# A change to a kernel

A Trainium2 kernel in raw Bass. Each change is traced through the code before it is run; then its result is given, and at the end why.

## The inputs

From the reference program:

~~~python
D_MODEL = 1024
BATCH = 1
SEQ = 512
DEPTH = 1
CONV_WIDTH = D_MODEL
CONV_K = 3
HEAD_DIM = 64
N_Q_HEADS = 8
N_KV_HEADS = 2
GQA_GROUP = N_Q_HEADS // N_KV_HEADS
WINDOW = 128
BLOCK = WINDOW
ROPE_THETA = 10000.0
Q_WIDTH = N_Q_HEADS * HEAD_DIM
KV_WIDTH = N_KV_HEADS * HEAD_DIM
D_FF = 2816
FFN_CONV_K = 3
EPS = 1e-5
IN_SIZES = (CONV_WIDTH, CONV_WIDTH, CONV_WIDTH, Q_WIDTH, KV_WIDTH, KV_WIDTH, D_MODEL, D_MODEL)
IN_WIDTH = sum(IN_SIZES)
IN_SPLITS = tuple(int(c) for c in np.cumsum(IN_SIZES)[:-1])
N_SB_HEADS = 8
N_FOX_HEADS = 8
SB_WIDTH = N_SB_HEADS * HEAD_DIM
FOX_WIDTH = N_FOX_HEADS * HEAD_DIM
MIX_WIDTH = SB_WIDTH + FOX_WIDTH
IN_WIDTH_2 = 3 * SB_WIDTH + 3 * FOX_WIDTH + N_FOX_HEADS
BLOCK_Q = 128
N_MOD = 9
EPS_2 = 1e-6
_drawn_inputs = setup_inputs
def setup_inputs(seed=0):
    out = dict(first_inputs(seed))
    for name, value in second_inputs(seed + 1).items():
        if name != "x":
            out[name + "_2"] = value
    return out
def setup_inputs(seed=0):
    import zlib
    import numpy as np
    out = dict(_drawn_inputs(seed))
    spreads = {}
    factors = {'b_attn_out': 4.341,
     'sinks': 5.548,
     'norm_ffn_w': 3.777,
     'ffn_conv_b': 5.4,
     'b_mod_2': 3.639,
     'g_ffn1_2': 6.342,
     'g_mix_2': 4.565,
     'g_q_2': 8.0,
     'g_k_2': 8.0,
     'g_ffn2_2': 7.942}
    for name, (base, spread) in spreads.items():
        noise = np.random.default_rng([zlib.crc32(name.encode()), seed]).standard_normal(out[name].shape)
        drawn = base * np.exp(spread * noise) if base else spread * noise
        out[name] = jnp.asarray(drawn.astype(out[name].dtype))
    for name, factor in factors.items():
        out[name] = (out[name] * factor).astype(out[name].dtype)
    return out
~~~

## The kernel

This version passes the check below. Parts that the changes do not touch are left out, as marked.

~~~python
from contextlib import ExitStack
import numpy as np
import concourse.bass as bass
from concourse import mybir
from concourse.alu_op_type import AluOpType as ALU
ACT = mybir.ActivationFunctionType
F32 = mybir.dt.float32
F32R = mybir.dt.float32r
I32 = mybir.dt.int32
AX_X = mybir.AxisListType.X
P = 128
SEQ = 512
TB = SEQ // P
D_MODEL = 1024
KC = D_MODEL // P
# ... lines 16 to 18 left out
FF_PARTS = (8, 8, 6)
# ... lines 20 to 38 left out
SLOTS = 4
# ... lines 40 to 55 left out
W_N = 2 * P
# ... lines 57 to 75 left out
UNITS = []
U = {}
def stage_units(name, strips):
    U[name] = len(UNITS)
    UNITS.extend(strips)
# ... lines 81 to 86 left out
def ffn_units(name, a, a0, b, b0, down):
    t0 = 0
    for part, tiles in enumerate(FF_PARTS):
        stage_units((name, "up", part), [s for t in range(t0, t0 + tiles) for s in ((a, a0 + t * P, 0, KC), (b, b0 + t * P, 0, KC))])
        stage_units((name, "down", part), [(down, t * P, t0, tiles) for t in range(KC)])
        t0 += tiles
ffn_units(0, "w_ffn_up", 0, "w_ffn_up", D_FF, "w_ffn_down")
ffn_units(1, "w1_gate_2", 0, "w1_up_2", 0, "w1_down_2")
stage_units("gate_f", [("w_in_2", IN2["ff"] + N_FOX - P, 0, KC)])
stage_units("proj", [("w_in_2", IN2[s] + t * P, 0, KC) for names in (("sq", "sk", "sv"), ("fq", "fk", "fv")) for t in range(4) for s in names])
# ... lines 97 to 103 stand in the diff
FIRST_PAIR = {r: min(q for q in range(N_PAIRS) if PAIRS[q][:2] == r) for r in RUNS}
LAST_PAIR = {r: max(q for q in range(N_PAIRS) if PAIRS[q][:2] == r) for r in RUNS}
# ... lines 106 to 111 stand in the diff
    return sum(v < u and v % 2 == u % 2 for v in PLAIN)
def slot_loads(u):
    return sum(v <= u and v % SLOTS == u % SLOTS for v in PLAIN)
def pair_set(q):
    return (q - FIRST_PAIR[PAIRS[q][:2]]) % 2
# ... lines 117 to 123 left out
def nth_half(q, h):
    if h == 0:
        return 2 * q + (q in FIRST_PAIR.values())
    return 2 * q + (2 if q in LAST_PAIR.values() else 3)
def nth_product(q, n):
    first = FIRST_PAIR[PAIRS[q][:2]]
# ... lines 130 to 136 left out
DOWN_SLOT = {f: U[f, "down", 0] % SLOTS for f in (1, 2)}
assert all(U[f, "down", p] % SLOTS == DOWN_SLOT[f] for f in (1, 2) for p in range(3))
class Entries:
    def __init__(self, f):
        def at(n, half):
            return (DOWN_SLOT[f] + n) % SLOTS * 2 + half
        self.s1, self.s3 = at(1, 0), at(1, 1)
        self.w11, self.w12 = at(0, 0), at(0, 1)
        self.s2, self.s2_raw = at(2, 0), at(2, 1)
# ... lines 146 to 151 stand in the diff
SWAP_AT = {SLOTS: 0} | {SLOTS + n + 1: n for n in range(1, 5)}
THIRD = [U[n] + 2 for n in ((0, "up", 0), (1, "up", 0), "gate_f", (2, "up", 0))]
MOD_AT = {}
for _u in range(U["mix_out"] + 2, U[0, "down", 2]):
    _m = sum(map(len, MOD_AT.values()))
    MOD_AT[_u] = list(range(_m, min(_m + (2 if 0 <= _u - U[0, "down", 0] < KC else 1), MOD_CHUNKS)))
# ... lines 158 to 162 left out
for _f in range(3):
    for _p in range(3):
        Y_FILL[_f, _p] = 16 + _f * FF_TILES + sum(FF_PARTS[:_p])
# ... lines 166 to 186 left out
def f32(t):
    return t.bitcast(F32)
def two_blocks(nc, d, out):
    ctx = ExitStack()
    with ctx:
# ... lines 192 to 195 left out
        st_hi, st_raw, st_lo, st_sum = ([None, None] for _ in range(4))
# ... lines 197 to 207 left out
        w_hi = [sb(f"w_hi{n}", [P, KC, P], F32R) for n in range(SLOTS)]
        with ExitStack() as r0:
            w_raw = [sb(f"w_raw{n}", [P, KC, P], F32, r0) for n in range(SLOTS)]
        with ExitStack() as r0:
            w_lo = [sb(f"w_lo{n}", [P, KC, P], F32R, r0) for n in range(SLOTS)]
# ... lines 213 to 310 left out
        raw_in = [sem(f"raw_in{n}") for n in range(SLOTS)]
        hi_cut, lo_cut, unit_done = sem("hi_cut"), sem("lo_cut"), sem("unit_done")
# ... lines 313 to 364 left out
        def entries(t, first, n=1):
# ... lines 366 to 369 left out
        def vcol(name, k=0):
            return vec[:, VEC[name] + k:VEC[name] + k + 1]
        def bank(b):
# ... lines 373 to 378 stand in the diff
            return w.rearrange("(k p) n -> p k n", p=P)[:, k0:k0 + n_k, c:c + P]
        def tri(banks, j):
            return ps[:, banks[TRI_BANK[j]], TRI_COL[j]:TRI_COL[j] + TRI_N[j]]
# ... lines 382 to 431 left out
                e.dma_start(vec_rows[r:r + n, t, :], flat.rearrange("(r p) -> r p", p=P)).then_inc(vec_landed[t], 16)
        def sync(e):
            x_tok = d["x"][0].rearrange("(t p) n -> p t n", p=P)
# ... lines 435 to 441 stand in the diff
                e.wait_ge(bank_read[u % 2], banks_read(u) + 1)
                for r in range(0, P, 32):
                    e.dma_start(swapped[r:r + 32, n, :], src[r ^ 32:(r ^ 32) + 32, :]).then_inc(swap_landed[n], 16)
# ... lines 445 to 458 left out
            def load_gate(q):
                n = pair_set(q)
                if q - 2 >= FIRST_PAIR[PAIRS[q][:2]] or n == 0 and q > 0:
                    before = q - 2 if q - 2 >= FIRST_PAIR[PAIRS[q][:2]] else q - 1
                    e.wait_ge(blocks_summed, 2 * before + 2)
                    e.wait_ge(strips_summed, 2 * before + 2)
                    e.wait_ge(part_lo, nth_lo(before, "a"))
                    if before == q - 1:
                        e.wait_ge(product_done, nth_product(before, 3))
                name, c, _, _ = UNITS[PAIR_UNIT[q]]
                e.dma_start(entries(st_raw[n], spot(q).w11, 2).rearrange("p (k n) -> p k n", n=P), strip(PAIR_UNIT[q])).then_inc(gate_in[n], 16)
            def load_up_top(q):
                n = pair_set(q)
                if q - 2 >= FIRST_PAIR[PAIRS[q][:2]]:
                    e.wait_ge(product_done, nth_product(q - 2, 7))
                e.dma_start(st_raw[n][:, spot(q).s3, :, :], strip(PAIR_UNIT[q] + 1)[:, 0:KH, :]).then_inc(up_in[n], 16)
            def load_up_bottom(q):
                n = pair_set(q)
                if q - 2 >= FIRST_PAIR[PAIRS[q][:2]]:
                    e.wait_ge(product_done, nth_product(q - 2, 4))
                e.dma_start(st_raw[n][:, spot(q).w22, :, :], strip(PAIR_UNIT[q] + 1)[:, KH:KC, :]).then_inc(up_in[n], 16)
            def load_pairs(run):
                first, last = FIRST_PAIR[run], LAST_PAIR[run]
                if run == RUNS[0]:
                    e.wait_ge(mod_taken, MOD_CHUNKS)
# ... lines 484 to 492 stand in the diff
                for q in range(first + 2, last + 1):
                    load_up_top(q)
                    if q < last:
                        load_gate(q + 1)
                    load_up_bottom(q)
            for u in range(SLOTS, N_UNITS):
                for run in RUNS:
                    if u == PAIR_UNIT[FIRST_PAIR[run]]:
                        load_pairs(run)
                if u in IN_PAIR:
                    continue
                slot_before = max(v for v in PLAIN if v < u and v % SLOTS == u % SLOTS)
                e.wait_ge(unit_done, units_before(slot_before) + 1)
                if slot_before < u - SLOTS:
                    q = max(q for q in range(N_PAIRS) if PAIR_UNIT[q] < u) - 1
                    e.wait_ge(blocks_summed, 2 * q + 2)
                    if (u - DOWN_SLOT[PAIRS[q][0]]) % SLOTS < 2:
# ... lines 510 to 512 left out
                if U["w_o"] + SLOTS < u < U["w_o"] + SLOTS + OPEN_STRIPS:
                    e.wait_ge(raw_in[(u - 1) % SLOTS], 16 * slot_loads(u - 1))
# ... lines 515 to 530 left out
        def scalar(e):
            own = [0]
            def after_own(ins):
                ins.then_inc(act_own, 1)
                own[0] += 1
                e.wait_ge(act_own, own[0])
            cut = [0]
            def cut_hi(u):
                if u not in PLAIN or u < cut[0]:
                    return
                assert units_before(u) == units_before(cut[0])
# ... lines 542 to 548 stand in the diff
                    after_own(e.activation(rstd[:, half(h)], total_bank(h), ACT.Ln, bias=EPS_COL[EPS_OF[which]], scale=1.0 / D_MODEL))
                    e.activation(rstd[:, half(h)], rstd[:, half(h)], ACT.Exp, scale=-0.5).then_inc(rstd_set, 1)
            def norm(which, first_unit, groups=0):
# ... lines 552 to 555 left out
                if first_unit:
                    e.wait_ge(unit_done, units_before(first_unit))
# ... lines 558 to 573 left out
            def part_t(f, m):
                e.wait_ge(t_set, 4 * (f - 1) + SUM_ORDER.index(m) + 1)
                if (f, m) == (1, 0):
                    e.wait_ge(mod_turned, sum(MOD_BANKS))
                e.activation(t_hi[:, m, :, :], t_raw[:, m, :, :], ACT.Copy).then_inc(t_hi_set, 1)
            def residual(u0, which=None):
# ... lines 580 to 585 stand in the diff
                        e.wait_ge(bank_read[u % 2], banks_read(u) + 1)
                        e.activation(t_b[c % 2][:, :], x[:, c, :], ACT.Square).then_inc(squared, 1)
                    elif which:
# ... lines 589 to 605 left out
            def first_hi(h, c):
# ... lines 607 to 609 left out
                e.activation(u_hi[:, c, half(h)], half_bank(h, c), ACT.Copy, scale=GAIN["mix"](c)).then_inc(half_hi if h == 0 else u_hi_set, 1)
# ... lines 611 to 624 left out
            for n, c in enumerate(QKV):
                u = U["qkv"] + n
                cut_hi(u + 2)
                e.wait_ge(unit_done, units_before(u) + 1)
# ... lines 629 to 631 left out
                e.activation(dst, ubank(u), ACT.Identity, bias=vcol("b_in", IN1["q"] // P + c)).then_inc(bank_read[u % 2], 1)
                if n < 4:
                    for v in (2 * n, 2 * n + 1):
                        e.wait_ge(x_turned, v + 1)
                        e.activation(x[:, v, :], bank(2 + v % 2), ACT.Copy).then_inc(x_set, 1)
                if n == 2:
                    e.wait_ge(first_in, 16)
                    e.wait_ge(v_turned, 1)
                    e.activation(v1[:, :, :], bank(6).rearrange("p (t n) -> p t n", n=P), ACT.Copy).then_inc(v_set, 1)
# ... lines 641 to 645 left out
            def stage_heads(n, q_src, k_src, v_src):
                e.activation(q_hi2, q_src, ACT.Copy, scale=SCALE).then_inc(q_hi_set, 1)
                e.activation(k_hi2, k_src, ACT.Copy).then_inc(q_hi_set, 1)
                if v_src is not None:
                    stage_values(v_src)
            def stage_values(v_src):
                for h in range(2):
                    cols = slice(HEAD_DIM * h, HEAD_DIM * (h + 1))
                    e.activation(v_hi[:, :, h, cols], v_src(h), ACT.Copy).then_inc(v_hi_set, 1)
# ... lines 655 to 661 left out
            def win_cut(n):
                e.wait_ge(w_turned, n + 1)
                for b, at, w in win_pieces(n):
                    e.activation(w_p_hi[:, at:at + w], ps[:, b, 0:w], ACT.Copy).then_inc(p_hi_set, 1)
            e.wait_ge(row_landed, 32)
            for r in range(4):
                for j in range(2):
                    t = 2 * r + j
                    for s, sec in enumerate(("cc", "cx", "cb", "gc")):
# ... lines 671 to 685 left out
                        if step == 5:
                            for h in range(2):
                                e.wait_ge(w_valued, 2 * r + h + 1)
                                e.activation(q1[own_rows(h), r, :], bank(O_BANKS[h])[own_rows(1 - h)], ACT.Copy).then_inc(w_low, 1)
                        cut_hi(u + 2)
                        if sec == "cc":
                            e.wait_ge(unit_done, units_before(u) + 1)
                            e.wait_ge(y_lo_set, max(0, t - 1))
                            e.activation(t_b[j][:, :], ubank(u), ACT.Identity, bias=vcol("b_in", IN1["cc"] // P + t)).then_inc(bank_read[u % 2], 1)
                        elif sec == "cb":
                            e.wait_ge(bank_read[u % 2], banks_read(u) + 1)
                            e.activation(y_hi[:, t, :], t_b[j][:, :], ACT.Copy).then_inc(y_hi_set, 1)
                        elif sec == "gc":
                            e.wait_ge(unit_done, units_before(u) + 1)
                            e.activation(g_conv[:, t, :], ubank(u), ACT.Sigmoid, bias=vcol("b_in", IN1["gc"] // P + t)).then_inc(bank_read[u % 2], 1)
            for c in range(KC // 2):
# ... lines 702 to 705 left out
                e.activation(o_hi[:, c, :], q1[:, c, :], ACT.Copy).then_inc(o_hi_set, 1)
            for c in range(KC):
                cut_hi(U["conv_out"] + c + 2)
            for t in range(KC):
                u = U["merge"] + 2 * t
                cut_hi(u + 2)
                e.wait_ge(unit_done, units_before(u) + 1)
                if t >= 2:
                    e.wait_ge(y_lo_set, Y_FILL["merge"] + t - 1)
                e.activation(t_b[t % 2][:, :], ubank(u), ACT.Sigmoid, bias=vcol("b_in", IN1["ga"] // P + t)).then_inc(bank_read[u % 2], 1)
                cut_hi(u + 3)
                e.wait_ge(hidden_set, t + 1)
                e.activation(y_hi[:, t, :], t_b[t % 2][:, :], ACT.Copy).then_inc(y_hi_set, 1)
            residual(U["mix_out"], "ffn0")
            def part_gate(q):
                n = pair_set(q)
                e.wait_ge(gate_in[n], 16 * pair_loads(q))
                e.activation(entries(st_hi[n], spot(q).w11, 2), entries(st_raw[n], spot(q).w11, 2), ACT.Copy).then_inc(part_hi, 1)
            def part_sums(q):
                n = pair_set(q)
                e.wait_ge(strips_summed, 2 * q + 1)
                e.wait_ge(strips_summed, 2 * q + 2)
                e.activation(entries(st_hi[n], spot(q).s1, 2), entries(st_raw[n], spot(q).s1, 2), ACT.Copy).then_inc(part_hi, 1)
            def part_second(q):
                n = pair_set(q)
                e.wait_ge(blocks_summed, 2 * q + 1)
                e.activation(entries(st_hi[n], spot(q).s2), entries(st_sum[n], spot(q).s2_raw), ACT.Copy).then_inc(part_hi, 1)
            def part_last(q):
                n = pair_set(q)
                e.wait_ge(blocks_summed, 2 * q + 2)
                e.activation(entries(st_hi[n], spot(q).w22, 2), entries(st_raw[n], spot(q).w22, 2), ACT.Copy).then_inc(part_hi, 1)
            def beside_plain(f, part, t):
                if (f, part) in TOKEN_RUNS and t == 1:
# ... lines 739 to 748 stand in the diff
            def finish(q):
                e.wait_ge(pair_hidden, q + 1)
                e.activation(y_hi[:, PAIRS[q][2], :], pair_tile(q)[:, :], ACT.Copy).then_inc(y_hi_set, 1)
            def keep_sum(q):
# ... lines 753 to 755 left out
                e.activation(t_sb(q), pair_bank(q, 0), ACT.Copy).then_inc(kept, 1)
            def pairs(f, part):
                first, last = FIRST_PAIR[f, part], LAST_PAIR[f, part]
                for q in range(first, last + 1):
                    if q > first:
                        part_sums(q)
                        part_second(q)
# ... lines 763 to 765 left out
                    e.activation(q1_sb, pair_bank(q, 0), ACT.Copy).then_inc(kept, 1)
                    part_last(q)
                    tokens = (f, part) in TOKEN_RUNS and q == first
# ... lines 769 to 790 left out
                    e.activation(q1_sb, pair_bank(q, 2), ACT.Copy).then_inc(kept, 1)
                second_silu(last)
                finish(last)
            def ffn(f, last=None):
                for part, tiles in enumerate(FF_PARTS):
                    u0 = U[f, "up", part]
                    y0 = Y_FILL[f, part]
                    for t in range(PLAIN_TILES[f][part] if f else tiles):
# ... lines 799 to 802 left out
                        e.wait_ge(unit_done, units_before(u) + 1)
                        e.wait_ge(y_lo_set, y0 + t - 1)
                        if f == 0:
                            e.activation(t_a[j][:, 2:2 + SEQ], ubank(u), ACT.Copy).then_inc(bank_read[u % 2], 1)
                            e.wait_ge(hidden_pre, KC + g + 1)
                            e.activation(t_b[j][:, :], t_b[j][:, :], ACT.Silu).then_inc(hidden_act, 1)
                        else:
# ... lines 810 to 812 left out
                            e.activation(t_b[j][:, :], ubank(u), ACT.Silu).then_inc(bank_read[u % 2], 1)
# ... lines 814 to 817 left out
                        e.activation(y_hi[:, t, :], t_b[j][:, :], ACT.Copy).then_inc(y_hi_set, 1)
# ... lines 819 to 836 left out
            def stage_q(q_src, n0):
                e.activation(q_hi2, q_src, ACT.Copy, scale=SCALE).then_inc(st_q_hi, 1)
            def stage_k(k_src):
                e.activation(k_hi2, k_src, ACT.Copy).then_inc(st_q_hi, 1)
            def take_v(i):
                u = p0 + 3 * i + 2
                e.wait_ge(unit_done, units_before(u) + 1)
                if i:
                    e.wait_ge(pv_turned, i)
                e.activation(v_t, ubank(u), ACT.Copy).then_inc(proj_v, 1)
            def stage_v(i):
                u = p0 + 3 * i + 2
                e.wait_ge(pv_turned, i + 1)
                for h in range(2):
                    cols = slice(HEAD_DIM * h, HEAD_DIM * (h + 1))
                    e.activation(v_hi[:, :, h, cols], ubank(u).rearrange("p (t n) -> p t n", n=P)[:, :, cols], ACT.Copy).then_inc(st_v_hi, 1)
# ... lines 853 to 873 left out
            def fox_cut(i, n):
                e.wait_ge(fx_turned, 2 * (i - N_SB) + n + 1)
                for b, at, w in packed(slot_banks(i, n)):
                    e.activation(p_hi[n][:, at:at + w], ps[:, b, 0:w], ACT.Copy).then_inc(pt_hi, 1)
# ... lines 878 to 898 left out
            def take_q(i):
                u = p0 + 3 * i
                e.wait_ge(unit_done, units_before(u) + 1)
                e.activation(fq[:, :], ubank(u), ACT.Copy).then_inc(bank_read[u % 2], 1)
            def take_low(i):
                for n in range(2):
                    e.wait_ge(at_valued, 2 * i + n + 1)
                    e.activation(pair_out(i)[own_rows(n)], value_bank(i, n)[own_rows(1 - n)], ACT.Copy).then_inc(low_out, 1)
            def fill_head(c):
                e.wait_ge(second_out, c + 1)
                e.activation(head_hi(c), pair_out(c), ACT.Copy).then_inc(u_hi_set, 1)
            u = U["gate_f"]
            cut_hi(p0 + 2)
            e.wait_ge(unit_done, units_before(u) + 1)
            stage_q(ubank(p0), 0)
            e.wait_ge(u_lo_set, (FILL["mix2"] + 1) * KC)
            e.wait_ge(unit_done, units_before(u) + 2)
            e.activation(t_b[0][:, :], ubank(u), ACT.Copy).then_inc(bank_read[u % 2], 1)
            e.wait_ge(unit_done, units_before(p0) + 2)
# ... lines 918 to 929 left out
            e.activation(nf[:, :], bank(5), ACT.Copy, scale=-1.0).then_inc(nf_set, 1)
            for i in range(N_SB):
# ... lines 932 to 937 left out
                if i + 1 < N_SB:
                    e.wait_ge(unit_done, units_before(u) + 1)
# ... lines 940 to 945 left out
                if i + 1 < N_SB:
                    e.wait_ge(unit_done, units_before(u) + 2)
# ... lines 948 to 996 left out
            u0 = U[2, "down", 2]
            for c in range(KC + 1):
                if c < KC:
                    cut_hi(u0 + c + 2)
                for h in range(2 if c == KC else 1 if c else 0):
                    cols = half(h) if c == KC else slice(0, SEQ)
                    e.wait_ge(out_turned, c + h)
                    e.activation(out_sb[:, c - 1, cols], bank(out_bank(c - 1, h))[:, cols], ACT.Copy).then_inc(out_copied, 1)
        def vector(e):
            own = [0]
            def after_own(ins):
                ins.then_inc(dve_own, 1)
                own[0] += 1
                e.wait_ge(dve_own, own[0])
            cut = [0]
            def cut_lo(u):
                if u not in PLAIN or u < cut[0]:
                    return
                assert units_before(u) == units_before(cut[0])
                cut[0] = u + 1
                n_k = UNITS[u][3]
                e.wait_ge(hi_cut, units_before(u) + 1)
                if u == U["gate_f"]:
# ... lines 1020 to 1026 stand in the diff
                if which == "ffn1":
                    if c == 0:
                        e.tensor_scalar(ssum_b[:, :], t_b[0][:, :], w2e[:, 0:1], None, ALU.mult).then_inc(summed_b, 1)
# ... lines 1030 to 1040 left out
            def norm(which, first_unit):
                f = FILL[which]
                n0 = SQ[which] * N_NORM
                def low(c, cols=slice(0, SEQ), ready=None):
# ... lines 1045 to 1048 left out
                    dst, src, hi = u_lo[:, c, cols], scaled_tile(c)[:, cols], f32(u_hi[:, c, cols])
# ... lines 1050 to 1076 left out
            def token_sum(f, m):
                b11, b12 = (u_top[:, :, half(h)] for h in range(2))
                b21, b22 = (u_bottom[:, :, half(h)] for h in range(2))
                e.wait_ge(dve_own, own[0])
# ... lines 1081 to 1093 left out
            def token_low(f, m):
                e.wait_ge(t_hi_set, 4 * (f - 1) + m + 1)
                e.tensor_tensor(t_lo[:, m, :, :], t_raw[:, m, :, :], f32(t_hi[:, m, :, :]), ALU.subtract).then_inc(t_lo_set, 1)
            def residual(u0, gain=None, which=None):
                for c in range(KC):
# ... lines 1099 to 1105 left out
                    if u < N_UNITS - 1:
                        e.wait_ge(unit_done, units_before(u) + 1)
                    if u0 == U[1, "down", 0]:
                        e.wait_ge(x_final, c + 1)
                    halves = [half(0), half(1)] if c == KC - 1 and (which or u0 == U[2, "down", 2]) else [slice(0, SEQ)]
                    for cols in halves:
                        src = ubank(u)
                        if u == N_UNITS - 1:
                            h = halves.index(cols)
                            src = last_bank(h)
                            e.wait_ge((last_half, unit_done)[h], (1, units_before(N_UNITS))[h])
# ... lines 1117 to 1121 left out
                    if which == "ffn1" and 0 <= c - 2 < MOD_BANKS[3]:
                        mod_sum(3, c - 2)
                    if which and c < KC - 1:
# ... lines 1125 to 1130 stand in the diff
                if u0 == U[0, "down", 1]:
                    for k in range(MOD_BANKS[1]):
                        mod_sum(1, k)
                    mod_finish(0)
                    mod_finish(1)
                if u0 == U[1, "down", 0]:
# ... lines 1137 to 1197 left out
            def first_lo(h, c):
                e.wait_ge(half_hi if h == 0 else u_hi_set, c + 1)
                e.scalar_tensor_tensor(out=u_lo[:, c, half(h)], in0=half_bank(h, c), scalar=GAIN["mix"](c), in1=f32(u_hi[:, c, half(h)]),
                                       op0=ALU.mult, op1=ALU.subtract).then_inc(half_lo if h == 0 else u_lo_set, 1)
# ... lines 1202 to 1253 left out
            def stage_heads(n, q_src, k_src, v_src):
                e.wait_ge(q_hi_set, 2 * n + 1)
                e.scalar_tensor_tensor(out=q_lo2, in0=q_src, scalar=SCALE, in1=f32(q_hi2), op0=ALU.mult, op1=ALU.subtract).then_inc(q_lo_set, 1)
                e.wait_ge(q_hi_set, 2 * n + 2)
                e.tensor_tensor(k_lo2, k_src, f32(k_hi2), ALU.subtract).then_inc(q_lo_set, 1)
                if v_src is not None:
                    stage_values(n, v_src)
            def stage_values(n, v_src):
                for h in range(2):
                    cols = slice(HEAD_DIM * h, HEAD_DIM * (h + 1))
                    e.wait_ge(v_hi_set, 2 * n + h + 1)
                    e.tensor_tensor(v_hi[:, :, h, own_rows(1 - h)], v_src(h), f32(v_hi[:, :, h, cols]), ALU.subtract).then_inc(v_lo_set, 1)
# ... lines 1266 to 1280 left out
            def cut_banks(pieces, n0):
                for i, (b, at, w) in enumerate(pieces):
                    e.wait_ge(p_hi_set, n0 + i + 1)
                    e.tensor_tensor(w_p_lo[:, at:at + w], ps[:, b, 0:w], f32(w_p_hi[:, at:at + w]), ALU.subtract).then_inc(p_lo_set, 1)
            e.wait_ge(row_landed, 32)
            for r in range(4):
                for j in range(2):
                    t = 2 * r + j
                    for s, sec in enumerate(("cc", "cx", "cb", "gc")):
# ... lines 1290 to 1315 left out
                        if sec == "cx":
                            e.wait_ge(unit_done, units_before(u) + 1)
# ... lines 1318 to 1322 left out
                        elif sec == "cb":
                            e.wait_ge(unit_done, units_before(u) + 1)
# ... lines 1325 to 1328 left out
                            e.tensor_tensor(y_lo[:, t, :], y, f32(y_hi[:, t, :]), ALU.subtract).then_inc(y_lo_set, 1)
            for c in range(KC // 2):
                e.wait_ge(o_hi_set, c + 1)
                e.tensor_tensor(o_lo[:, c, :], q1[:, c, :], f32(o_hi[:, c, :]), ALU.subtract).then_inc(o_lo_set, 1)
            for c in range(KC):
                u = U["conv_out"] + c
                cut_lo(u + 2)
                e.wait_ge(unit_done, units_before(u) + 1)
                e.wait_ge(bank_read[(U["conv"] + 31) % 2], banks_read(U["conv"] + 31) + 1)
                e.tensor_tensor(g_conv[:, c, :], g_conv[:, c, :], ubank(u), ALU.mult).then_inc(bank_read[u % 2], 1)
            for t in range(KC):
# ... lines 1340 to 1343 left out
                e.wait_ge(unit_done, units_before(u) + 2)
# ... lines 1345 to 1350 left out
                e.tensor_tensor(y_lo[:, t, :], t_b[j][:, :], f32(y_hi[:, t, :]), ALU.subtract).then_inc(y_lo_set, 1)
# ... lines 1352 to 1354 left out
            def low_part(q, kind, out_, raw, hi):
                e.wait_ge(part_hi, nth_hi(q, kind))
                e.tensor_tensor(out_, raw, f32(hi), ALU.subtract).then_inc(part_lo, 1)
            def part_gate(q):
                n = pair_set(q)
                low_part(q, "a", entries(st_lo[n], spot(q).low11, 2), entries(st_raw[n], spot(q).w11, 2), entries(st_hi[n], spot(q).w11, 2))
            def part_second(q):
                n = pair_set(q)
                e.wait_ge(blocks_summed, 2 * q + 2)
                low_part(q, "b", entries(st_hi[n], spot(q).s2_raw), entries(st_sum[n], spot(q).s2_raw), entries(st_hi[n], spot(q).s2))
            def part_sums(q):
                n = pair_set(q)
                low_part(q, "c", entries(st_lo[n], spot(q).s1, 2), entries(st_raw[n], spot(q).s1, 2), entries(st_hi[n], spot(q).s1, 2))
            def part_last(q):
                n = pair_set(q)
                low_part(q, "d", entries(st_lo[n], spot(q).w22, 2), entries(st_raw[n], spot(q).w22, 2), entries(st_hi[n], spot(q).w22, 2))
            def add_strips(q):
                n = pair_set(q)
                w = st_raw[n]
                e.wait_ge(up_in[n], 32 * pair_loads(q))
                e.wait_ge(gate_in[n], 16 * pair_loads(q))
                e.tensor_tensor(entries(w, spot(q).s1), entries(w, spot(q).s3), entries(w, spot(q).w22), ALU.add).then_inc(strips_summed, 1)
                e.wait_ge(strips_summed, 2 * q + 1)
                e.tensor_tensor(entries(w, spot(q).s3), entries(w, spot(q).s3), entries(w, spot(q).w11), ALU.add).then_inc(strips_summed, 1)
                e.tensor_tensor(entries(st_sum[n], spot(q).s2_raw), entries(w, spot(q).s1), entries(w, spot(q).w11), ALU.add).then_inc(blocks_summed, 1)
            def add_last(q):
                n = pair_set(q)
                e.wait_ge(blocks_summed, 2 * q + 1)
                if q > 1:
                    e.wait_ge(product_done, nth_product(q - 2, 3))
                e.tensor_tensor(entries(st_raw[n], spot(q).s4), entries(st_sum[n], spot(q).s2_raw), entries(st_raw[n], spot(q).w12), ALU.add).then_inc(blocks_summed, 1)
            def beside_plain(f, part, t):
# ... lines 1387 to 1403 stand in the diff
                    token_sum(f, 2)
            def behind_plain(f, part, t):
                if (f, part) == (0, 2) and t > 2:
                    for k in range(2 * t - 6, 2 * t - 4):
                        mod_sum(2, k)
                if (f, part) not in TOKEN_RUNS:
# ... lines 1410 to 1417 left out
            def pairs(f, part):
                first, last = FIRST_PAIR[f, part], LAST_PAIR[f, part]
                for q in range(first, last + 2):
                    before, ahead = q > first, q <= last
                    last_sums = (f, part) in TOKEN_RUNS and q == first
# ... lines 1423 to 1476 left out
            def low_hidden(q):
                t = PAIRS[q][2]
                e.wait_ge(y_hi_set, pair_y(q))
                e.tensor_tensor(y_lo[:, t, :], pair_tile(q)[:, :], f32(y_hi[:, t, :]), ALU.subtract).then_inc(y_lo_set, 1)
            def ffn(f, gain=None, last=None, final=False):
                for part, tiles in enumerate(FF_PARTS):
                    u0 = U[f, "up", part]
                    y0 = Y_FILL[f, part]
                    for t in range(PLAIN_TILES[f][part] if f else tiles):
# ... lines 1486 to 1498 left out
                        e.wait_ge(unit_done, units_before(u) + 2)
# ... lines 1500 to 1503 left out
                        e.tensor_tensor(t_b[j][:, :], t_b[j][:, :], ubank(u + 1), ALU.mult).then_inc(bank_read[(u + 1) % 2], 1)
                        within_plain(f, part, t)
                        e.wait_ge(y_hi_set, y0 + t + 1)
                        e.tensor_tensor(y_lo[:, t, :], t_b[j][:, :], f32(y_hi[:, t, :]), ALU.subtract).then_inc(y_lo_set, 1)
# ... lines 1508 to 1588 left out
            def square_low(t, c):
                e.wait_ge(head_sq, 2 * t + c + 1)
                e.tensor_tensor(sq_lo[c][:, :], t_b[c][:, :], f32(sq_hi[c][:, :]), ALU.subtract).then_inc(head_low, 1)
# ... lines 1592 to 1600 left out
            def fill_head(pos):
                e.wait_ge(u_hi_set, FILL["heads"] * KC + pos + 1)
                e.tensor_tensor(head_lo(pos), pair_out(pos), f32(head_hi(pos)), ALU.subtract).then_inc(u_lo_set, 1)
            cut_lo(p0 + 2)
            stage_q(ubank(p0), 0).then_inc(bank_read[p0 % 2], 1)
            stage_k(ubank(p0 + 1), 1).then_inc(bank_read[(p0 + 1) % 2], 1)
# ... lines 1607 to 1611 left out
            e.scalar_tensor_tensor(out=fl, in0=fa, scalar=0.0, in1=fe, op0=ALU.min, op1=ALU.subtract).then_inc(f_exp, 1)
# ... lines 1613 to 1619 left out
            for i in range(N_SB):
# ... lines 1621 to 1628 left out
                if not last:
                    stage_q(ubank(u), staged(i)).then_inc(bank_read[u % 2], 1)
# ... lines 1631 to 1634 left out
                else:
                    stage_k(ubank(u + 1), staged(i) + 1).then_inc(bank_read[(u + 1) % 2], 1)
# ... lines 1637 to 1681 left out
        def gpsimd(e):
# ... lines 1683 to 1692 left out
            e.wait_ge(unit_done, units_before(U["gate_f"]))
# ... lines 1694 to 1708 left out
            for n, at in enumerate((32, HEAD_DIM + 32)):
                rows = slice(at, at + N_FOX)
                e.wait_ge(aux_set, n + 1)
                e.tensor_tensor(gates[rows, :], nf[rows, :], f32(gates[rows, :]), ALU.subtract).then_inc(aux_set, 1)
        def tensor(e):
# ... lines 1714 to 1717 left out
            def three(out_, left, right, start, stop, skip=False):
                mm(out_, left[0], right[0], start, skip, skip=skip and not start)
                mm(out_, left[0], right[1], False, skip, skip=skip)
# ... lines 1721 to 1727 stand in the diff
                elif u >= 2 and u not in THIRD:
                    e.wait_ge(bank_read[u % 2], banks_read(u))
                for k in range(n_k):
                    if within and k == within[0]:
# ... lines 1732 to 1738 stand in the diff
                    mm(ps[:, b, 0:2 * P], ones_r[:, :], mask_win[:, :], True, True)
            def unit_pair(u, acts, ready):
                for v in (u, u + 1):
                    e.wait_ge(lo_cut, units_before(v) + 1)
                    if v >= 2:
                        e.wait_ge(bank_read[v % 2], banks_read(v))
                for k in range(KC):
                    e.wait_ge(u_hi_set, ready + k + 1)
                    for v in (u, u + 1):
                        c = v % SLOTS
                        mm(ubank(v), w_hi[c][:, k, :], acts(k)[0], k == 0, False)
                        mm(ubank(v), w_lo[c][:, k, :], acts(k)[0], False, False)
                    e.wait_ge(u_lo_set, ready + k + 1)
                    for v in (u, u + 1):
                        ins = mm(ubank(v), w_hi[v % SLOTS][:, k, :], acts(k)[1], False, k == KC - 1)
                        if k == KC - 1:
                            ins.then_inc(unit_done, 1)
            def gate_trio(u, ready):
                for v in (u, u + 1, u + 2):
                    e.wait_ge(lo_cut, units_before(v) + 1)
# ... lines 1759 to 1761 left out
                for k in range(KC):
                    last = k == KC - 1
                    e.wait_ge(u_hi_set, ready + k + 1)
                    for n in (1, 0, 2):
# ... lines 1766 to 1768 left out
                        if last:
                            e.wait_ge(u_lo_set, ready + k + 1)
                            mm(ubank(u + n), w[n][:, k, :], u_lo[:, k, :], False, True).then_inc(unit_done, 1)
# ... lines 1772 to 1796 left out
            def half_strip(u, h, k):
                if k == 0 and h == 0:
                    e.wait_ge(lo_cut, units_before(u) + 1)
                e.wait_ge(half_lo if h == 0 else u_lo_set, k + 1)
                ins = three(ubank(u)[:, half(h)], (w_hi[u][:, k, :], w_lo[u][:, k, :]), (u_hi[:, k, half(h)], u_lo[:, k, half(h)]), k == 0, k == KC - 1)
                if k == KC - 1 and h == 1:
                    ins.then_inc(unit_done, 1)
# ... lines 1804 to 1869 left out
            def win_scores(r):
# ... lines 1871 to 1877 left out
                for b in range(TB):
                    bs, ks = slice(b * P, (b + 1) * P), slice(max(b - 1, 0) * P, (b + 1) * P)
                    own = regs[b] if b else [reg[:, P:W_N] for reg in regs[b]]
# ... lines 1881 to 1931 left out
            def fourth_product(q):
                hi, lo = st_hi[pair_set(q)], st_lo[pair_set(q)]
# ... lines 1934 to 1937 left out
            def third_product(q):
                hi, lo = st_hi[pair_set(q)], st_lo[pair_set(q)]
# ... lines 1940 to 1944 left out
            def pairs(f, part):
# ... lines 1946 to 1948 left out
                for q in range(first, last + 1):
                    hi, lo = st_hi[pair_set(q)], st_lo[pair_set(q)]
# ... lines 1951 to 2170 left out
            def last_unit(u):
                c, n_k = u % SLOTS, UNITS[u][3]
# ... lines 2173 to 2181 left out
            u0 = U[2, "down", 2]
# ... lines 2183 to 2208 left out
~~~

## The check

Each version is built for the chip and then run in the instruction-level simulator with its race detector on. The run must end, and the outputs must be finite and agree with the reference within bounds. A version can fail by a data race, a semaphore race, a deadlock, NaN or inf, wrong values, a read of memory that it has not written, or a refusal by the build. The simulator fills memory that was never written with NaN and refuses most reads of bytes that still belong to an earlier tile.

## Change 1, to the kernel above

~~~diff
--- before.py
+++ after.py
@@ -97,7 +97,7 @@
 stage_units("w_o", [("w_o_2", t * P, 0, KC) for t in range(KC)])
 ffn_units(2, "w2_gate_2", 0, "w2_up_2", 0, "w2_down_2")
 N_UNITS = len(UNITS)
-PLAIN_TILES = {1: (3, 1, 1), 2: (3, 1, 1)}
+PLAIN_TILES = {1: (3, 0, 0), 2: (3, 0, 0)}
 RUNS = [(f, p) for f in (1, 2) for p in range(3) if PLAIN_TILES[f][p] < FF_PARTS[p]]
 PAIRS = [(f, p, t) for f, p in RUNS for t in range(PLAIN_TILES[f][p], FF_PARTS[p])]
 N_PAIRS = len(PAIRS)
@@ -106,6 +106,7 @@
 PAIR_UNIT = [U[f, "up", p] + 2 * t for f, p, t in PAIRS]
 IN_PAIR = {u + n for u in PAIR_UNIT for n in range(2)}
 PLAIN = [u for u in range(N_UNITS) if u not in IN_PAIR]
+HOSTED = {U[f, "down", p] + c for f, p in RUNS if (FF_PARTS[p] - PLAIN_TILES[f][p]) % 2 == 0 for c in range(SLOTS)}
 def units_before(u):
     return sum(v < u for v in PLAIN)
 def banks_read(u):
@@ -146,6 +147,7 @@
         self.low11, self.low12 = at(2, 0), at(2, 1)
         self.w22, self.s4 = at(3, 0), at(3, 1)
 ENTRIES = {f: Entries(f) for f in (1, 2)}
+BEFORE_RUN = {U[f, "down", p - 1]: (f, p) for f, p in RUNS if PLAIN_TILES[f][p] == 0}
 KH = KC // 2
 SUM_ORDER = (0, 1, 3, 2)
 TOKEN_RUNS = [run for run in RUNS if run[1] == 0]
@@ -373,6 +375,17 @@
             return ps[:, b, :]
         def ubank(u):
             return ps[:, {U["w_o"] + 2: 3, U["w_o"] + 3: LATE_BANK, **dict.fromkeys(THIRD, AUX)}.get(u, u % 2), :]
+        def strip_tile(u, own, host):
+            if u not in HOSTED:
+                return own[u % SLOTS]
+            n = u % SLOTS
+            return host[0][:, 2 * n:2 * n + 2, :, :].rearrange("p a k n -> p (a k) n")
+        def raw_tile(u):
+            return strip_tile(u, w_raw, st_raw)
+        def hi_tile(u):
+            return strip_tile(u, w_hi, st_hi)
+        def lo_tile(u):
+            return strip_tile(u, w_lo, st_lo)
         def strip(u):
             name, c, k0, n_k = UNITS[u]
             w = d[name] if len(d[name].shape) == 2 else d[name][0]
@@ -435,7 +448,7 @@
             def load_x(tb):
                 e.dma_start(x_in[:, tb, :], x_tok[:, tb, :]).then_inc(x_landed[tb], 16)
             def load_strip(u):
-                e.dma_start(w_raw[u % SLOTS][:, 0:UNITS[u][3], :], strip(u)).then_inc(raw_in[u % SLOTS], 16)
+                e.dma_start(raw_tile(u)[:, 0:UNITS[u][3], :], strip(u)).then_inc(raw_in[u % SLOTS], 16)
             def swap_halves(n):
                 u = U["qkv"] + (n + 1 if n else 0)
                 src = q1[:, n - 1, :] if n else k1[:, 0, :]
@@ -484,9 +497,13 @@
                 load_gate(first)
                 load_up_top(first)
                 load_up_bottom(first)
-                e.wait_ge(unit_done, units_before(PAIR_UNIT[first] - 1))
-                load_gate(first + 1)
-                e.wait_ge(unit_done, units_before(PAIR_UNIT[first]))
+                if PLAIN_TILES[run[0]][run[1]]:
+                    e.wait_ge(unit_done, units_before(PAIR_UNIT[first] - 1))
+                    load_gate(first + 1)
+                    e.wait_ge(unit_done, units_before(PAIR_UNIT[first]))
+                else:
+                    e.wait_ge(unit_done, units_before(PAIR_UNIT[first]))
+                    load_gate(first + 1)
                 load_up_top(first + 1)
                 load_up_bottom(first + 1)
                 load_gate(first + 2)
@@ -542,7 +559,7 @@
                 cut[0] = u + 1
                 n_k = UNITS[u][3]
                 e.wait_ge(raw_in[u % SLOTS], 16 * slot_loads(u))
-                e.activation(w_hi[u % SLOTS][:, 0:n_k, :], w_raw[u % SLOTS][:, 0:n_k, :], ACT.Copy).then_inc(hi_cut, 1)
+                e.activation(hi_tile(u)[:, 0:n_k, :], raw_tile(u)[:, 0:n_k, :], ACT.Copy).then_inc(hi_cut, 1)
             def root(which):
                 for h in range(2):
                     e.wait_ge(total_done, 2 * SQ[which] + h + 1)
@@ -580,6 +597,8 @@
                 for c in range(KC):
                     u = u0 + c
                     cut_hi(u + 2)
+                    if c == KC - 3 and u0 in BEFORE_RUN:
+                        prepare_run(*BEFORE_RUN[u0])
                     if which and c >= 2:
                         e.wait_ge(summed, SQ[which] * N_SUM + c - 1)
                     if which and c < KC - 1:
@@ -739,10 +758,12 @@
                     part_t(f, 0)
                     part_t(f, 1)
                 if (f, part) in RUNS and t == PLAIN_TILES[f][part] - 1:
-                    first = FIRST_PAIR[f, part]
-                    part_gate(first)
-                    part_sums(first)
-                    part_second(first)
+                    prepare_run(f, part)
+            def prepare_run(f, part):
+                first = FIRST_PAIR[f, part]
+                part_gate(first)
+                part_sums(first)
+                part_second(first)
             def second_silu(q):
                 e.wait_ge(gates_set, nth_half(q, 1))
                 e.activation(pair_tile(q)[:, half(1)], pair_tile(q)[:, half(1)], ACT.Silu).then_inc(hidden_act, 1)
@@ -1020,7 +1041,7 @@
                     w = w_hi[u % SLOTS]
                     e.tensor_tensor(w[:, :, 0:N_FOX], w_raw[u % SLOTS][:, :, P - N_FOX:P], f32(w[:, :, P - N_FOX:P]), ALU.subtract).then_inc(lo_cut, 1)
                     return
-                e.tensor_tensor(w_lo[u % SLOTS][:, 0:n_k, :], w_raw[u % SLOTS][:, 0:n_k, :], f32(w_hi[u % SLOTS][:, 0:n_k, :]), ALU.subtract).then_inc(lo_cut, 1)
+                e.tensor_tensor(lo_tile(u)[:, 0:n_k, :], raw_tile(u)[:, 0:n_k, :], f32(hi_tile(u)[:, 0:n_k, :]), ALU.subtract).then_inc(lo_cut, 1)
             def add_square(which, c):
                 n = SQ[which] * N_SUM + c
                 e.wait_ge(squared, SQ[which] * N_SQ + c + 1)
@@ -1125,6 +1146,8 @@
                         add_square(which, c)
                     for m in MOD_AT.get(u, ()):
                         mod_chunk(m)
+                    if c == KC - 3 and u0 in BEFORE_RUN:
+                        prepare_run(*BEFORE_RUN[u0])
                     if u0 == U[0, "down", 1] and c in (2, 3, 4):
                         for k in range(2 * c - 4, min(2 * c - 2, MOD_BANKS[0])):
                             mod_sum(0, k)
@@ -1387,17 +1410,17 @@
                 if (f, part) not in RUNS or t < PLAIN_TILES[f][part] - 1:
                     return
                 first = FIRST_PAIR[f, part]
-                if (f, part) in TOKEN_RUNS:
-                    part_gate(first)
-                    add_strips(first)
-                    add_last(first)
-                    part_second(first)
-                else:
-                    add_strips(first)
-                    add_last(first)
-                    part_gate(first)
-                    part_second(first)
-                    part_sums(first)
+                part_gate(first)
+                add_strips(first)
+                add_last(first)
+                part_second(first)
+            def prepare_run(f, part):
+                first = FIRST_PAIR[f, part]
+                add_strips(first)
+                add_last(first)
+                part_gate(first)
+                part_second(first)
+                part_sums(first)
             def within_plain(f, part, t):
                 if (f, part) in TOKEN_RUNS and t == 2:
                     part_sums(FIRST_PAIR[f, part])
@@ -1721,7 +1744,7 @@
                 return mm(out_, left[1], right[0], False, stop or skip, skip=skip)
             def unit(u, acts, ready=None, within=None):
                 n_k = UNITS[u][3]
-                c = u % SLOTS
+                hi, lo = hi_tile(u), lo_tile(u)
                 e.wait_ge(lo_cut, units_before(u) + 1)
                 if u == U["w_o"] + OPEN_STRIPS:
                     e.wait_ge(p_cut, cuts_before(N_STEPS - 1) + 3)
@@ -1732,7 +1755,7 @@
                         within[1]()
                     if ready:
                         e.wait_ge(ready[0], ready[1] + k + 1)
-                    ins = three(ubank(u), (w_hi[c][:, k, :], w_lo[c][:, k, :]), acts(k), k == 0, k == n_k - 1)
+                    ins = three(ubank(u), (hi[:, k, :], lo[:, k, :]), acts(k), k == 0, k == n_k - 1)
                 ins.then_inc(unit_done, 1)
             def keep_busy(n, b=2):
                 for _ in range(n):
~~~

### Trace

1. Hunks in order.
- `PLAIN_TILES` becomes (3, 0, 0) for f = 1, 2.
- `HOSTED` names the first four down units of each run with an even number of pairs.
- `BEFORE_RUN` maps the preceding down group to a run without plain tiles.
- `strip_tile`, `raw_tile`, `hi_tile` and `lo_tile` send a hosted unit to entries 2n, 2n+1 of `st_raw[0]`, `st_hi[0]`, `st_lo[0]`.
- `load_strip` uses `raw_tile`.
- `load_pairs` orders `load_gate(first + 1)` after a fuller `unit_done` wait.
- `cut_hi` uses the tiles.
- The scalar residual calls `prepare_run` at c = 5, and scalar `prepare_run` is split out.
- `cut_lo` uses the tiles.
- The vector residual calls `prepare_run` at c = 5, and vector `beside_plain` splits.
- `unit` takes its weights from the tiles.

2. Counts. `FF_PARTS` is (8, 8, 6), so the runs of one f have 5, 8 and 6 pairs; before, they had 5, 7 and 5. `pair_set` counts from the run's first pair. With 5 pairs the last is in set 0 and the second to last in set 1. With 8 or 6 the last is in set 1 and the second to last in set 0. `HOSTED` is therefore the units c = 0..3 of down parts 1 and 2.

3. Which set overlies the plain tiles? `load_gate(first)` takes set 0 with no wait for plain units of its own run, while `load_gate(first + 1)`, in set 1, waits on `unit_done`. So set 1 is the one sharing space with `w_raw`, `w_hi`, `w_lo`; the allocations are left out. With an even run the last pair still holds set 1 when the down loads begin, and set 0 is the free one, which agrees with `host[0]`.

4. Loading hosted down+c, c = 0..3, part 1. `slot_before` is the old down+4+c: the 16 up units are not plain, and the asserted equal `DOWN_SLOT` matches the residue. The wait on its `unit_done` is long met. Since `slot_before < u - SLOTS`, q is the second to last pair, in set 0, and `blocks_summed` must reach 2q+2. The further waits for that q are in left-out lines; they name the same relative pair, which is now in the hosted set just as it used to be in the plain set.

5. Loading down+4..7, in the `w` tiles and so possibly over set 1. `slot_before = u - 4` is hosted, so only its `unit_done` is awaited. Could the last pair still read set 1? The down units need that pair's hidden tile as an operand, and the Trainium skill states that matmuls start and complete in program order. Completion of down+0 therefore implies that the last pair's products are finished. Its scalar and vector cuts fed those products. The overwrite is ordered.

6. Next run's first pair into set 0. `load_pairs` is reached after the load of down+7 has been issued, and that load waited for `units_before(down+3) + 1`. All four hosted units have then finished on the PE, and their raw tiles had been read by both cuts before that. So `load_gate(first)`, `load_up_top(first)` and `load_up_bottom(first)` overwrite dead bytes. `before = q - 1` is the run's last pair, later than the set-0 pair, so those waits remain sufficient. `part_gate` waits `gate_in[0]`, so its write to `st_hi[0]` also follows; the vector writes to `st_lo[0]` wait on `part_hi`.

7. Second pair into set 1. In the new branch the wait is `units_before(PAIR_UNIT[first])`, which counts all eight preceding down units. Every `w` tile is finished before `load_gate(first + 1)`. The old form, `PAIR_UNIT[first] - 1`, would have counted only seven of them; the branch avoids that.

8. Does `prepare_run` at c = 5 deadlock? Scalar calls `cut_hi(down+7)` first, then waits `gate_in`. The load chain needs down+7 issued, hence down+3 done, and nothing later from scalar. Scalar `part_sums` needs `strips_summed` from vector at its c = 5, after unit down+5; scalar cut down+5 at its c = 3. Vector has consumed the banks through down+5 by then. If vector's `cut_lo(down+7)` sat later, `add_strips` still would not depend on down+7. `load_gate(first + 1)` waits for down+7, but `prepare_run` needs only the first pair, loaded earlier on the queue. No cycle.

9. Order within `prepare_run`. Scalar increments `part_hi` in order a, c, b; vector does strips, last, a, b, c. These are the orders of the former non-token branches, so the `nth_hi` and `nth_lo` ordinals keep their meaning. `add_last` waits `product_done` of q-2, the second to last pair of the previous run, finished before any down unit. `blocks_summed` advances 2q+1, 2q+2 in the vector queue.

10. `raw_in` counts. `slot_loads(u)` runs over `PLAIN` and includes hosted units; each still increments `raw_in[u % SLOTS]`. A second load of a slot waits for the earlier unit to be done, so two increments of 16 cannot mix.

11. Operands. `host[0][:, 2n:2n+2, :, :]` flattens two entries of KH = 4 into KC = 8 by 128. `load_up_top` indexes `st_raw` as four dimensions, which agrees. Part 2 takes 0:6 of it. The dtype pairs match, F32 raw and F32R high, if `st_hi` and `st_lo` are as their use shows. Is entry slot 0 of `st_lo[0]` backed? No printed pair line uses it, and its allocation is left out.

12. Other users of a hosted unit's weights. `unit` is switched. `last_unit` still sets `c = u % SLOTS`; its visible partner is unit N_UNITS - 1, down+7, not hosted. `unit_pair`, `gate_trio` and `half_strip` serve projections. `cut_hi(u + 2)` at c = 6, 7 now names pair units and returns. The assert on `units_before` holds because the next plain unit follows with no count gap.

13. PSUM and `y`. `banks_read` runs over `PLAIN`, and each dropped tile took one unit of each parity, so parity is kept. `y_hi` tile 0 of the new part is written only after its pair's products, behind all earlier down matmuls on the PE. The waits at the head of the tensor `pairs` and the definition of `pair_tile` are left out. `prepare_run` is a closure defined before any residual listed in `BEFORE_RUN` runs.

14. Forecast. No printed line produces a failure. The riskiest access is the reuse of set 0, first by the hosted strips and then by the next run; the second is closed by the down+7 load's wait on down+3. What stays open is what else lies in set 0's memory during the last down group. A pass is more likely than a race.

Verdict before the run: it passes the check (chance of passing: 69 in 100).

### Result

The version passed the check.

## Why change 1 passed

A near version failed with a data race:

~~~text
RaceCondition: Single-core race (core 0)
WRITE(st_raw1) without proper synchronization with prior op WRITE(w_raw1) that updates raw_in1 to 608, but this WRITE only waited on raw_in1 >= 592. Both are SDMA packets (numbered per (queue, engine) ring, over the whole run, in the order their producers registered them): prior is packets on HWDGE queue of SP (qSPDynamicHW) engines 0,1,2,3,4,5,6,7,8,9,10,11,12,13,14,15 (#278 on engine 0); current is packets on HWDGE queue of SP (qSPDynamicHW) engines 0,1,2,3,4,5,6,7,8,9,10,11,12,13,14,15 (#282 on engine 0): same ring (engine 0), but no packet from #278 up to (not including) #282 carries DMB o [cut]
[cut]
~~~

From that version to this one:

~~~diff
--- before.py
+++ after.py
@@ -498,7 +498,11 @@
                 load_up_top(first)
                 load_up_bottom(first)
-                e.wait_ge(unit_done, units_before(PAIR_UNIT[first] - 1))
-                load_gate(first + 1)
-                e.wait_ge(unit_done, units_before(PAIR_UNIT[first]))
+                if PLAIN_TILES[run[0]][run[1]]:
+                    e.wait_ge(unit_done, units_before(PAIR_UNIT[first] - 1))
+                    load_gate(first + 1)
+                    e.wait_ge(unit_done, units_before(PAIR_UNIT[first]))
+                else:
+                    e.wait_ge(unit_done, units_before(PAIR_UNIT[first]))
+                    load_gate(first + 1)
                 load_up_top(first + 1)
                 load_up_bottom(first + 1)
~~~

The easiest place to break is `load_gate(first + 1)`, which writes set 1. With `PLAIN_TILES` at 0, `PAIR_UNIT[first] - 1` is the last down unit, down+7, so `units_before(PAIR_UNIT[first] - 1)` covers only down+0 to down+6. The new branch waits on `units_before(PAIR_UNIT[first])` before that load, which includes down+7. Its completion also orders its weight load before the new write.

The near version kept the short wait, and its message fits. The writer into `st_raw1` is this load: the only lines that differ change the wait before it, and #282 is four packets after #278, which fits `load_gate(first)`, `load_up_top(first)`, `load_up_bottom(first)` and then `load_gate(first + 1)`. If the staged sections total 70 units before the first FFN, as the visible loops suggest, `DOWN_SLOT[1]` is 2 and part 0's down+7 is unit 161, slot 1. It is the 38th load of that slot, 38 × 16 = 608, while 592 is the 37th, down+3. The race is then at the boundary between parts 0 and 1 of f = 1.

In the kernel before the change the unit left uncounted was the last plain tile's second strip, in slot `DOWN_SLOT + 1`, not `DOWN_SLOT + 3`. The gate write probably does not reach that tile; the aliasing is left out, so the page does not show which bytes of `w_raw1` the gate's two entries overlie.

The Trainium skill's DMA page says that two DMAs on one queue are not ordered, so the SP queue alone could not close it.

On a chip. No chip run of this version is shown, and a pass in the simulator leaves that open.

The trace in hindsight. The forecast was right. Step 7 decided it: it named the short wait as counting seven of eight units, which is the near version's race. Step 3's inference that set 1 shares space with the plain tiles rested on left-out allocations; the message supports it by naming `st_raw1` against `w_raw1`.

Step 11 is false in "No printed pair line uses it", said of entry slot 0: with `DOWN_SLOT` 2 and 3 by the same count of units, slot 0 holds `low11` for f = 1 and `s1` for f = 2. The `st_lo` slot unused by pairs is slot `DOWN_SLOT`.

Step 6 followed only even runs; after five pairs the last is itself in set 0. The pass settles, for the simulator, the doubts left open in steps 11, 13 and 14.

To carry over. When the plain units before a run are removed, recompute which unit an expression such as `PAIR_UNIT[first] - 1` now names, and whether the wait still covers the last load into memory that the next DMA overwrites.
